# Attention value product: high and low probability halves in one 512-column matmul, with wider staging buffers for the evacuation

A Trainium2 kernel in Tile, reviewed for correctness before it was run.

## The reference

~~~python
import jax, jax.numpy as jnp
from jax import lax
import numpy as np
D_MODEL = 1024
BATCH = 1
SEQ = 1024
DEPTH = 1
CHUNK = 64
Q_BLOCK = 128
CONV_DIM = D_MODEL // 2
CONV_WIDTH = 3
N_HEADS = 8
NOPE_DIM = 64
ROPE_DIM = 32
V_DIM = 64
Q_LORA = 384
KV_LORA = 256
ROPE_THETA = 10000.0
D_FF = 2816
PLE_DIM = 256
EPS = 1e-6
QK_DIM = NOPE_DIM + ROPE_DIM
SPLIT_SIZES = (CONV_DIM, CONV_DIM, CONV_DIM, Q_LORA, KV_LORA, ROPE_DIM, D_MODEL, D_MODEL)
N_IN = CONV_DIM * 3 + Q_LORA + KV_LORA + ROPE_DIM + 2 * D_MODEL
kernel_name = "hybrid_conv_mla_gated_stream_block"
def _rmsnorm(x, g):
    xf = x.astype(jnp.float32)
    y = xf * lax.rsqrt(jnp.mean(xf * xf, axis=-1, keepdims=True) + EPS)
    return (y * g.astype(jnp.float32)).astype(x.dtype)
def _causal_dwconv3(x, w):
    s = x.shape[1]
    xp = jnp.pad(x, ((0, 0), (CONV_WIDTH - 1, 0), (0, 0)))
    return xp[:, 0:s] * w[0] + xp[:, 1:s + 1] * w[1] + xp[:, 2:s + 2] * w[2]
def _rope(x, positions):
    half = ROPE_DIM // 2
    inv = 1.0 / (ROPE_THETA ** (jnp.arange(half, dtype=jnp.float32) * (2.0 / ROPE_DIM)))
    ang = positions.astype(jnp.float32)[..., None] * inv
    cos = jnp.cos(ang)[:, :, None, :]
    sin = jnp.sin(ang)[:, :, None, :]
    xf = x.astype(jnp.float32)
    x1, x2 = xf[..., :half], xf[..., half:]
    return jnp.concatenate([x1 * cos - x2 * sin, x2 * cos + x1 * sin], axis=-1).astype(x.dtype)
def _chunk_causal_attention(q, k, v):
    bsz, s, h, dqk = q.shape
    nblk = s // Q_BLOCK
    scale = dqk ** -0.5
    k_chunk = jnp.arange(s) // CHUNK
    qb = q.reshape(bsz, nblk, Q_BLOCK, h, dqk).transpose(1, 0, 2, 3, 4)
    kf = k.astype(jnp.float32)
    vf = v.astype(jnp.float32)
    neg = jnp.finfo(jnp.float32).min
    def one_block(args):
        qi, bi = args
        q_chunk = (bi * Q_BLOCK + jnp.arange(Q_BLOCK)) // CHUNK
        mask = k_chunk[None, :] <= q_chunk[:, None]
        sc = jnp.einsum('bqhd,bkhd->bhqk', qi.astype(jnp.float32), kf) * scale
        sc = jnp.where(mask[None, None], sc, neg)
        pr = jax.nn.softmax(sc, axis=-1)
        return jnp.einsum('bhqk,bkhd->bqhd', pr, vf)
    out = lax.map(one_block, (qb, jnp.arange(nblk)))
    return out.transpose(1, 0, 2, 3, 4).reshape(bsz, s, h, v.shape[-1]).astype(v.dtype)
def setup_inputs(seed: int = 0) -> dict:
    key = jax.random.key(seed)
    ks = jax.random.split(key, 32)
    L = DEPTH
    f32 = jnp.float32
    def w(k, shape, fan_in):
        return jax.random.normal(k, shape, f32) * (fan_in ** -0.5)
    def gain(k, shape):
        return 1.0 + 0.05 * jax.random.normal(k, shape, f32)
    x = jax.random.normal(ks[0], (BATCH, SEQ, D_MODEL), f32)
    p = jax.random.normal(ks[1], (DEPTH, BATCH, SEQ, PLE_DIM), f32)
    offset = jax.random.randint(ks[2], (BATCH, 1), 0, 4096, dtype=jnp.int32)
    positions = offset + jnp.arange(SEQ, dtype=jnp.int32)[None, :]
    return {
        "x": x,
        "p": p,
        "positions": positions,
        "g_mix_pre": gain(ks[3], (L, D_MODEL)),
        "w_in": w(ks[4], (L, D_MODEL, N_IN), D_MODEL),
        "conv_a_w": w(ks[5], (L, CONV_WIDTH, CONV_DIM), CONV_WIDTH),
        "w_a_out": w(ks[6], (L, CONV_DIM, D_MODEL), CONV_DIM),
        "g_q_lat": gain(ks[7], (L, Q_LORA)),
        "w_q_up": w(ks[8], (L, Q_LORA, N_HEADS * QK_DIM), Q_LORA),
        "g_kv_lat": gain(ks[9], (L, KV_LORA)),
        "w_kv_up": w(ks[10], (L, KV_LORA, N_HEADS * (NOPE_DIM + V_DIM)), KV_LORA),
        "w_b_out": w(ks[11], (L, N_HEADS * V_DIM, D_MODEL), N_HEADS * V_DIM),
        "w_o": w(ks[12], (L, D_MODEL, D_MODEL), D_MODEL),
        "g_mix_post": gain(ks[13], (L, D_MODEL)),
        "g_ffn_pre": gain(ks[14], (L, D_MODEL)),
        "w_ffn_up": w(ks[15], (L, D_MODEL, 2 * D_FF), D_MODEL),
        "conv_ffn_w": w(ks[16], (L, CONV_WIDTH, 2 * D_FF), CONV_WIDTH),
        "b_ffn_conv": 0.01 * jax.random.normal(ks[17], (L, 2 * D_FF), f32),
        "w_ffn_down": w(ks[18], (L, D_FF, D_MODEL), D_FF),
        "g_ffn_post": gain(ks[19], (L, D_MODEL)),
        "w_ple_proj": w(ks[20], (L, PLE_DIM, D_MODEL), PLE_DIM),
        "w_ple_gate": w(ks[21], (L, D_MODEL, D_MODEL), D_MODEL),
        "g_ple_post": gain(ks[22], (L, D_MODEL)),
    }
def reference(x, p, positions, g_mix_pre, w_in, conv_a_w, w_a_out, g_q_lat, w_q_up,
              g_kv_lat, w_kv_up, w_b_out, w_o, g_mix_post, g_ffn_pre, w_ffn_up,
              conv_ffn_w, b_ffn_conv, w_ffn_down, g_ffn_post, w_ple_proj, w_ple_gate,
              g_ple_post):
    bsz, s, _ = x.shape
    split_pts = list(np.cumsum(SPLIT_SIZES)[:-1])
    h = x
    for i in range(DEPTH):
        u = _rmsnorm(h, g_mix_pre[i])
        z = u @ w_in[i]
        a_b, a_c, a_x, q_lat, kv_lat, k_rope, gate_a, gate_b = jnp.split(z, split_pts, axis=-1)
        ya = a_b * _causal_dwconv3(a_c * a_x, conv_a_w[i])
        ya = ya @ w_a_out[i]
        q = (_rmsnorm(q_lat, g_q_lat[i]) @ w_q_up[i]).reshape(bsz, s, N_HEADS, QK_DIM)
        kv = (_rmsnorm(kv_lat, g_kv_lat[i]) @ w_kv_up[i]).reshape(bsz, s, N_HEADS, NOPE_DIM + V_DIM)
        q_nope, q_pe = q[..., :NOPE_DIM], q[..., NOPE_DIM:]
        k_nope, v = kv[..., :NOPE_DIM], kv[..., NOPE_DIM:]
        q_pe = _rope(q_pe, positions)
        k_pe = _rope(k_rope[:, :, None, :], positions)
        q_full = jnp.concatenate([q_nope, q_pe], axis=-1)
        k_full = jnp.concatenate(
            [k_nope, jnp.broadcast_to(k_pe, (bsz, s, N_HEADS, ROPE_DIM))], axis=-1)
        ob = _chunk_causal_attention(q_full, k_full, v).reshape(bsz, s, N_HEADS * V_DIM)
        yb = ob @ w_b_out[i]
        mixed = jax.nn.sigmoid(gate_a) * ya + jax.nn.sigmoid(gate_b) * yb
        h = h + _rmsnorm(mixed @ w_o[i], g_mix_post[i])
        u2 = _rmsnorm(h, g_ffn_pre[i])
        up = _causal_dwconv3(u2 @ w_ffn_up[i], conv_ffn_w[i]) + b_ffn_conv[i]
        f_gate, f_val = up[..., :D_FF], up[..., D_FF:]
        f = (jax.nn.gelu(f_gate, approximate=True) * f_val) @ w_ffn_down[i]
        h = h + _rmsnorm(f, g_ffn_post[i])
        e = p[i] @ w_ple_proj[i]
        g = jax.nn.sigmoid(h @ w_ple_gate[i])
        h = h + _rmsnorm(e * g, g_ple_post[i])
    return h
_drawn_inputs = setup_inputs
def setup_inputs(seed=0):
    import zlib
    import numpy as np
    out = dict(_drawn_inputs(seed))
    spreads = {}
    factors = {'g_q_lat': 8.0, 'g_kv_lat': 8.0, 'b_ffn_conv': 7.772}
    for name, (base, spread) in spreads.items():
        noise = np.random.default_rng([zlib.crc32(name.encode()), seed]).standard_normal(out[name].shape)
        drawn = base * np.exp(spread * noise) if base else spread * noise
        out[name] = __import__('jax').numpy.asarray(drawn.astype(out[name].dtype))
    for name, factor in factors.items():
        out[name] = (out[name] * factor).astype(out[name].dtype)
    return out
~~~

## The kernel before

This version passed the check below.

~~~python
import math
from contextlib import ExitStack
import concourse.bass as bass
import concourse.tile as tile
from concourse import bass_utils, mybir
from concourse._compat import with_exitstack
from concourse.masks import make_identity
F32 = mybir.dt.float32
F32R = mybir.dt.float32r
I32 = mybir.dt.int32
AF = mybir.ActivationFunctionType
ALU = mybir.AluOpType
AX = mybir.AxisListType
P = 128
S = 1024
HALF = 512
D = 1024
NH = 8
EPS = 1e-6
SCALE = 96 ** -0.5
NEG = -3.0e38
MAGIC = 12582912.0
NFF = 22
NSLOT = 51
QUADS = (9, 13, 17, 21, 25, 29, 34, 38)
NBLK = 7
INV_2PI_BITS = 0x28BE60DB9391054A
def _turn_parts(n):
    parts = []
    v = INV_2PI_BITS
    top = 62
    for i in range(n):
        lo = top - 12 * (i + 1)
        parts.append(float((v >> lo) & 0xFFF) * 2.0 ** (lo - 64))
    return parts
COL = {}
_n = 0
for _name, _cnt in (
    ("g_mix_pre", 8), ("g_q_lat", 3), ("g_kv_lat", 2), ("g_mix_post", 8), ("g_ffn_pre", 8),
    ("g_ffn_post", 8), ("g_ple_post", 8), ("conv_a", 12), ("conv_f", 132), ("b_f", 44),
    ("inv", 1), ("sign", 1),
):
    COL[_name] = _n
    _n += _cnt
NVEC = _n
class Ring:
    def __init__(self, items):
        self.items = list(items)
        self.n = 0
    def __call__(self):
        self.n += 1
        return self.items[(self.n - 1) % len(self.items)]
    def become(self, items):
        k = self.n % len(self.items)
        old = self.items[k:] + self.items[:k]
        self.items = [i for i in items if i not in old] + [i for i in old if i in items]
        self.n = 0
@with_exitstack
def kernel_body(
    ctx: ExitStack,
    tc: tile.TileContext,
    x: bass.AP,
    p: bass.AP,
    pos: bass.AP,
    vec: bass.AP,
    w_ple: bass.AP,
    w_in: bass.AP,
    w_aout: bass.AP,
    w_q: bass.AP,
    w_k: bass.AP,
    w_v: bass.AP,
    w_bout: bass.AP,
    w_o: bass.AP,
    w_up: bass.AP,
    w_down: bass.AP,
    w_gate: bass.AP,
    out: bass.AP,
):
    nc = tc.nc
    V, G, A = nc.vector, nc.gpsimd, nc.scalar
    cpool = ctx.enter_context(tc.tile_pool(name="const", bufs=1))
    apool = ctx.enter_context(tc.tile_pool(name="slots", bufs=1, reuse_waits="tile"))
    tiny = ctx.enter_context(tc.tile_pool(name="tiny", bufs=4))
    pspool = ctx.enter_context(tc.tile_pool(name="ps", bufs=1, space=bass.MemoryType.PSUM))
    dram = ctx.enter_context(tc.tile_pool(name="dram", bufs=1, space=bass.MemoryType.DRAM))
    psum = pspool.tile([P, 8 * HALF], F32, name="psum")
    held = [(None, None)] * NSLOT
    quad_of = {b + j: (b, j) for b in QUADS for j in range(4)}
    def slot(i, dt):
        b, j = quad_of.get(i, (i, None))
        if held[b][0] != dt:
            n = S if j is None else 4 * S
            held[b] = (dt, apool.tile([P, n], dt, tag=f"s{b}", name=f"s{b}"))
        t = held[b][1]
        return t if j is None else t[:, j * S : (j + 1) * S]
    def several(slots, dt, h):
        b, j = quad_of[slots[0]]
        slot(slots[0], dt)
        v = held[b][1].rearrange("p (k h n) -> p k h n", k=4, h=2)
        return v[:, j : j + len(slots), h, :]
    def f32(i):
        return slot(i, F32)
    def f32r(i):
        return slot(i, F32R)
    def hs(h):
        return slice(h * HALF, (h + 1) * HALF)
    def single(i, h):
        return f32(i)[:, hs(h)]
    def singles(*slots):
        return [(i, h) for i in slots for h in range(2)]
    def parts(i):
        return f32r(i)[:, hs(0)], f32r(i)[:, hs(1)]
    def f(ap):
        return ap.bitcast(F32)
    def bank(i, n=1):
        return psum[:, i * HALF : (i + n) * HALF]
    vecs = cpool.tile([P, NVEC], F32, name="vecs")
    ones = cpool.tile([P, P], F32, name="ones")
    ident = cpool.tile([P, P], F32, name="ident")
    V.memset(ones, 1.0)
    make_identity(nc, ident)
    def col(name, i=0):
        c = COL[name] + i
        return vecs[:, c : c + 1]
    d_e = dram.tile([8, P, S], F32, name="d_e")
    d_l = dram.tile([6, P, S], F32, name="d_l")
    d_yp = dram.tile([4, P, S], F32, name="d_yp")
    d_ya = dram.tile([8, P, S], F32, name="d_ya")
    d_sg = dram.tile([16, P, S], F32, name="d_sg")
    d_h1 = dram.tile([8, P, S], F32, name="d_h1")
    d_z = dram.tile([NFF, P, S], F32, name="d_z")
    d_f = dram.tile([NFF, P, S], F32, name="d_f")
    d_v = dram.tile([NH, P, 8, P], F32, name="d_v")
    d_trig = dram.tile([2, P, P], F32, name="d_trig")
    wblk = Ring(range(NBLK))
    last = []
    def split(src, hi, lo, eng=None):
        A.copy(hi, src)
        last.append((eng or V).tensor_sub(lo, src, f(hi)))
        return last[-1]
    def block(src, eng=None, dst=None):
        n = src.shape[1]
        hi, lo = parts(wblk() if dst is None else dst)
        split(src, hi[:, :n], lo[:, :n], eng or G)
        return hi, lo
    def wide(src, eng, at=(None, None)):
        hi, lo = (f32r(wblk() if i is None else i) for i in at)
        split(src, hi, lo, eng)
        return [(hi[:, hs(i)], lo[:, hs(i)]) for i in range(2)]
    def load_w(src, raws, cols=1024, dst=(None, None), eng=None):
        raw = f32(raws())
        nc.sync.dma_start(raw[:, :cols], src)
        return [block(raw[:, c : min(c + HALF, cols)], eng, d) for c, d in zip(range(0, cols, HALF), dst)]
    def load_all(w, raws, others):
        where = [None] * NBLK + list(others)
        return [load_w(w[c], raws, dst=where[2 * c : 2 * c + 2]) for c in range(8)]
    def wide_all(w, raws, others):
        where, ws = [None] * NBLK + list(others), []
        for c in range(8):
            raw = f32(raws())
            nc.sync.dma_start(raw, w[c])
            ws.append(wide(raw, V, where[2 * c : 2 * c + 2]))
        return ws
    def linear(out_ps, w, wc, X, half, cs=None, start=True, stop=True):
        n = len(X)
        cs = cs or slice(0, HALF)
        for a, (pw, px) in enumerate(((0, 0), (1, 0), (0, 1))):
            for k in range(n):
                c = wc + k * P
                nc.tensor.matmul(
                    out_ps,
                    w[c // HALF][pw][:, c % HALF : c % HALF + P],
                    X[k][half][px][:, cs],
                    start=start and a == 0 and k == 0,
                    stop=stop and a == 2 and k == n - 1,
                )
    def rstd(acc, dim, sb, rb, n=HALF):
        nb = n // P
        sums, R = bank(sb)[:, :nb], bank(rb)[:, :n]
        for j in range(nb):
            nc.tensor.matmul(
                sums[:, j : j + 1], acc[:, j * P : (j + 1) * P], ones[:, 0:1], start=True, stop=True
            )
        v, t, r = (tiny.tile([P, 4], F32, tag=f"rs_{x}", name=f"rs_{x}")[:, :nb] for x in "vtr")
        V.tensor_scalar(v, sums, 1.0 / dim, EPS, op0=ALU.mult, op1=ALU.add)
        A.activation(t, v, AF.Sqrt)
        V.reciprocal(r, t)
        V.tensor_mul(t, r, r)
        V.tensor_mul(t, t, v)
        V.tensor_scalar(t, t, -0.5, 1.5, op0=ALU.mult, op1=ALU.add)
        V.tensor_mul(r, r, t)
        for j in range(nb):
            nc.tensor.transpose(R[:, j * P : (j + 1) * P], r[:, j : j + 1].to_broadcast([P, P]), ident)
        return R
    def square_sum(acc, src, accs, sqs):
        n = src.shape[1]
        at = (accs if acc is None else sqs)()
        sq = (single(*at) if isinstance(at, tuple) else bank(at))[:, :n]
        A.activation(sq, src, AF.Square)
        if acc is None:
            return sq
        V.tensor_add(acc, acc, sq)
        return acc
    def x_blocks(u, slots):
        names = ("B11", "B21", "B22", "T2", "T3", "T1", "T4")
        where = {n: slots[4 * i : 4 * i + 4] for i, n in enumerate(names)}
        B, ends = {}, {}
        def operand(name, k0, h, n=2):
            B[name] = [parts(i) for i in where[name]]
            if where[name][0] not in quad_of:
                n = 1
            for i in range(0, 4, n):
                if n == 1:
                    ends[name] = split(single(u[k0 + i], h), *B[name][i], V)
                else:
                    to, of = where[name][i : i + n], u[k0 + i : k0 + i + n]
                    ends[name] = split(several(of, F32, h), several(to, F32R, 0), several(to, F32R, 1), V)
        def first():
            operand("B11", 0, 0)
            operand("B21", 4, 0)
        def sub(dst, a, b):
            d, a_, b_ = (several(u[k : k + 4], F32, h) for k, h in (dst, a, b))
            return V.tensor_sub(d, a_, b_)
        def second():
            b11, b12, b21, b22 = (0, 0), (0, 1), (4, 0), (4, 1)
            operand("B22", 4, 1)
            sub(b11, b12, b11)
            sub(b12, b22, b12)
            sub(b22, b22, b11)
            operand("T2", 4, 1)
            ends["sum"] = sub(b21, b21, b22)
        def third(w=None):
            with ExitStack() as after:
                for i in (ends["sum"], ends["T2"], *([w["end"]] if w else [])):
                    after.enter_context(tc.issue_after(i.ins))
                operand("T3", 0, 1)
                operand("T1", 0, 0)
                operand("T4", 4, 0)
            return ends["T4"].ins
        return B, first, second, third
    def prod(pt, w, blk):
        for a, (pw, px) in enumerate(((0, 0), (1, 0), (0, 1))):
            for k in range(4):
                nc.tensor.matmul(
                    pt, w[pw][:, k * P : (k + 1) * P], blk[k][px],
                    start=a == 0 and k == 0, stop=a == 2 and k == 3,
                )
    def first_row(src, B, raws, banks, d11, m1, add=False):
        raw = f32(raws())
        nc.sync.dma_start(raw, src)
        w = wide(raw, V)
        b1, b2 = bank(banks()), bank(banks())
        prod(b1, w[0], B["B11"])
        A.copy(m1, b1)
        prod(b2, w[1], B["B21"])
        if add:
            V.tensor_add(d11, d11, b2)
        else:
            A.copy(d11, b2)
    def weights(src0, src1, raws, early=False, who=(V, G, G, G)):
        r0, r1 = f32(raws()), f32(raws())
        nc.sync.dma_start(r1, src1)
        nc.sync.dma_start(r0, src0)
        a11, a12, a21, a22 = r0[:, hs(0)], r0[:, hs(1)], r1[:, hs(0)], r1[:, hs(1)]
        w = {}
        if not early:
            w["A11"], w["A12"] = wide(r0, who[0])
        w["A22"] = block(a22, who[1])
        who[2].tensor_add(a22, a21, a22)
        w["S3 made"] = who[3].tensor_sub(a21, a11, a21)
        V.tensor_sub(a11, a22, a11)
        V.tensor_sub(a12, a12, a11)
        w["S2"], w["S4"] = wide(r0, V)
        w["S3"], w["S1"] = wide(r1, V)
        w["end"] = last[-1]
        return w
    def pair(w, B, banks, out0, out1, hooks=(), add=None):
        d11, d12, d21, d22 = out0[:, hs(0)], out0[:, hs(1)], out1[:, hs(0)], out1[:, hs(1)]
        half = add == "half"
        add = None if half else add
        def times(a, b):
            pt = bank(banks())
            prod(pt, w[a], B[b])
            return pt
        m1, u3 = (d12, d22 if half else d21) if add is None else add
        u2 = m1
        if "A11" in w:
            A.copy(m1, times("A11", "B11"))
            V.tensor_add(d11, times("A12", "B21"), m1)
        else:
            with tc.issue_after(w["S3 made"].ins):
                G.tensor_add(d11, d11, m1)
        V.tensor_add(u2, times("S2", "T2"), m1)
        V.tensor_add(u3, times("S3", "T3"), u2)
        if half:
            G.tensor_add(d21, d21, u3)
        if add is not None:
            for d, u_ in ((d22, u3), (d21, u3), (d12, u2)):
                G.tensor_add(d, d, u_)
        pt = times("S1", "T1")
        for hook in hooks[:1]:
            hook()
        V.tensor_add(d22, u3 if add is None else d22, pt)
        V.tensor_add(d12, d12, pt)
        V.tensor_add(d21, d21, times("A22", "T4"))
        pt = times("S4", "B22")
        for hook in hooks[1:]:
            hook()
        V.tensor_add(d12, d12, pt)
    raws = Ring([7, 8, 42, 43])
    mm = Ring(range(6))
    SS, RB = 6, 7
    u = [*range(38, 42), *range(34, 38)]
    ps, rw = [f32(raws()) for _ in range(2)], [f32(raws()) for _ in range(2)]
    pX = [[None, None] for _ in range(2)]
    wple = [[None, None] for _ in range(2)]
    def load_p(h):
        for k in range(2):
            nc.sync.dma_start(ps[k][:, hs(h)], p[k * P : (k + 1) * P, hs(h)])
    def load_wple(c, i):
        nc.sync.dma_start(rw[c][:, hs(i)], w_ple[c][:, hs(i)])
    def load_x(h, ks):
        for k in ks:
            nc.sync.dma_start(single(u[k], h), x[k * P : (k + 1) * P, hs(h)])
    def split_p(h):
        for k in range(2):
            pX[k][h] = parts(21 + 2 * h + k)
            split(ps[k][:, hs(h)], *pX[k][h], V)
    load_p(0)
    load_wple(0, 0)
    A.dma_start(vecs, vec)
    load_x(0, range(4))
    load_wple(0, 1)
    load_x(0, range(4, 8))
    load_p(1)
    for i in range(2):
        load_wple(1, i)
    load_x(1, range(8))
    split_p(0)
    for i in range(2):
        wple[0][i] = block(rw[0][:, hs(i)], V if i == 0 else G)
    split_p(1)
    for i in range(2):
        wple[1][i] = block(rw[1][:, hs(i)], G)
    sqs, accs = Ring(singles(44)), Ring(singles(45))
    es = Ring(range(29, 33))
    B, first, second, third = x_blocks(u, [*range(9, 33), *range(38, 42)])
    for h in range(2):
        acc = None
        for k in range(8):
            acc = square_sum(acc, single(u[k], h), accs, sqs)
        R = rstd(acc, D, SS, RB)
        for k in range(8):
            t = single(u[k], h)
            V.scalar_tensor_tensor(t, t, col("g_mix_pre", k), R, op0=ALU.mult, op1=ALU.mult)
        if h == 0:
            first()
        e_ = [f32(es()) for _ in range(4)]
        for hh in range(2):
            for i in range(4):
                pt = bank(mm())
                linear(pt, wple[h], i * 2 * P, pX, hh)
                A.copy(e_[i][:, hs(hh)], pt)
        for i in range(4):
            A.dma_start(d_e[4 * h + i], e_[i])
    wblk.become([*range(NBLK), 33, 50])
    def gate_weights(i, early=False, who=(V, G, G, G)):
        return weights(w_in[17 + 2 * i], w_in[18 + 2 * i], raws, early, who)
    def gate_pair(i, o, o2, early=False, hooks=(), w=None):
        pair(w or gate_weights(i, early), B, mm, f32(o), f32(o2), hooks)
        for j, o_ in enumerate((o, o2)):
            for h in range(2):
                A.activation(single(o_, h), single(o_, h), AF.Sigmoid)
            A.dma_start(d_sg[2 * i + j], f32(o_))
    early, spilled = [47, 48, 45, 49], (0, 1, 6, 7)
    for n, i in enumerate([*spilled, *range(2, 6)]):
        o = f32(early[n % 4])
        first_row(w_in[17 + 2 * i], B, raws, mm, o[:, hs(0)], o[:, hs(1)])
        if i in spilled:
            nc.sync.dma_start(d_z[i], o)
    second()
    w = gate_weights(2, True, (V, V, V, V))
    behind = third(w)
    others = Ring([44, 46])
    def spilled_pair(i, o, hooks=()):
        nc.sync.dma_start(f32(o), d_z[i])
        gate_pair(i, o, others(), True, hooks)
    for n, i in enumerate(range(2, 6)):
        if n:
            with tc.issue_after(behind):
                w = gate_weights(i, True, (V, V, V, V) if n == 1 else (V, G, G, G))
        gate_pair(i, early[n], others(), True, w=w)
    for i in range(2):
        spilled_pair(i, early[i])
    def rotary_tables():
        tb = iter(range(11))
        def tt():
            i = next(tb)
            return f32(36 + i // 8)[:, (i % 8) * P : (i % 8 + 1) * P]
        posi = tt().bitcast(I32)
        A.dma_start(posi, pos)
        ang, ahr, al, r1, big, small, y, sn, cs = (tt() for _ in range(9))
        V.tensor_copy(ang, posi)
        V.tensor_scalar_mul(ang, ang, col("inv"))
        ah = tiny.tile([P, P], F32R, name="ah", bufs=1)
        V.tensor_copy(ah, ang)
        V.tensor_copy(ahr, f(ah))
        V.tensor_sub(al, ang, ahr)
        c = _turn_parts(5)
        def frac_of(dst, a, part):
            V.tensor_scalar(r1, a, part, MAGIC, op0=ALU.mult, op1=ALU.add)
            V.tensor_scalar(r1, r1, MAGIC, None, op0=ALU.subtract)
            V.scalar_tensor_tensor(dst, a, part, r1, op0=ALU.mult, op1=ALU.subtract)
        def frac(t_):
            V.tensor_scalar(r1, t_, MAGIC, MAGIC, op0=ALU.add, op1=ALU.subtract)
            V.tensor_sub(t_, t_, r1)
        frac_of(big, ahr, c[0])
        frac(big)
        for a, part in ((ahr, c[1]), (al, c[0])):
            frac_of(y, a, part)
            V.tensor_add(big, big, y)
        frac(big)
        frac_of(small, ahr, c[2])
        frac_of(y, al, c[1])
        V.tensor_add(small, small, y)
        for a, part in ((al, c[2]), (ahr, c[3]), (al, c[3]), (ahr, c[4])):
            V.scalar_tensor_tensor(small, a, part, small, op0=ALU.mult, op1=ALU.add)
        V.tensor_add(big, big, small)
        frac(big)
        V.tensor_scalar(y, big, -1.0, None, op0=ALU.mult)
        V.tensor_max(y, y, big)
        V.tensor_scalar(y, y, -1.0, 0.25, op0=ALU.mult, op1=ALU.add)
        V.tensor_scalar(big, big, 0.49999997, -0.49999997, op0=ALU.min, op1=ALU.max)
        A.activation(sn, big, AF.Sin, scale=2.0 * math.pi)
        A.activation(cs, y, AF.Sin, scale=2.0 * math.pi)
        A.dma_start(d_trig[0], cs)
        A.dma_start(d_trig[1], sn)
    def conv3(dst, src, ws, bias=None):
        w0, w1, w2 = ws
        if bias is None:
            A.activation(dst, src, AF.Copy, scale=w2)
        else:
            A.activation(dst, src, AF.Identity, bias=bias, scale=w2)
        for i, w in ((1, w1), (2, w0)):
            V.scalar_tensor_tensor(dst[:, i:], src[:, : S - i], w, dst[:, i:], op0=ALU.mult, op1=ALU.add)
    for g in range(2):
        ys = [34, 35]
        v, e = f32(47), f32(48)
        for j in range(2):
            ct = 2 * g + j
            pair(weights(w_in[4 + ct], w_in[8 + ct], raws), B, mm, v, e)
            V.tensor_mul(v, v, e)
            conv3(f32(ys[j]), v, [col("conv_a", ct * 3 + i) for i in range(3)])
        if g == 0:
            rotary_tables()
        pair(weights(w_in[2 * g], w_in[2 * g + 1], raws), B, mm, v, e)
        for j, z in ((1, e), (0, v)):
            V.tensor_mul(f32(ys[j]), f32(ys[j]), z)
            A.dma_start(d_yp[2 * g + j], f32(ys[j]))
    outs = Ring([47, 48, 34])
    Rs = {}
    for grp, dim, pairs in (("kv", 256, ((3, 4),)), ("q", 384, ((0, 1), (2, 5)))):
        acc = [None, None]
        for k0, k1 in pairs:
            o = outs(), outs()
            w1 = w_in[12 + k1] if k1 < 5 else w_in[33]
            pair(weights(w_in[12 + k0], w1, raws), B, mm, f32(o[0]), f32(o[1]))
            for k, o_ in zip((k0, k1), o):
                A.dma_start(d_l[k], f32(o_))
                if k < 5:
                    for h in range(2):
                        acc[h] = square_sum(acc[h], single(o_, h), accs, sqs)
        for h in range(2):
            R = rstd(acc[h], dim, SS, RB)
            Rs[grp, h] = single(35 if grp == "kv" else 36, h)
            A.copy(Rs[grp, h], R)
    outs = Ring([47, 48, 34, 44])
    yX = [[None, None] for _ in range(4)]
    w_ao = []
    def mixer_in():
        for k, i in enumerate(range(9, 13)):
            nc.sync.dma_start(f32(i), d_yp[k])
        for k, i in enumerate(range(9, 13)):
            for h in range(2):
                yX[k][h] = parts((25 if h == 0 else 29) + k)
                split(single(i, h), *yX[k][h], V if h else G)
    def mixer_load():
        w_ao.append(load_w(w_aout[len(w_ao)], raws))
    others = outs
    for i in (6, 7):
        spilled_pair(i, outs(), (mixer_in, mixer_load) if i == 7 else ())
    raws = Ring([7, 8])
    wblk.become(range(NBLK))
    lraw = Ring([46, 45, 47])
    lops = Ring([*range(9, 17), 48, 49])
    sas = Ring([40, 41])
    vss = Ring([17, 18])
    lX = [[None, None] for _ in range(5)]
    T = [f32(34), f32(37)]
    qfs, wqs = Ring(singles(45)), Ring([47, 44])
    Qs = Ring([19, 20, 17, 18])
    KE = [[21], [22]]
    KO = [[23, 46], [24]]
    def mixer_out(ft, h):
        pt = bank(mm())
        linear(pt, w_ao[ft // 2], (ft % 2) * 4 * P, yX, h)
        V.tensor_mul(sa[-1][:, hs(h)], sa[-1][:, hs(h)], pt)
        if h:
            A.dma_start(d_ya[ft], sa[-1])
    def latent(k, grp, g, i):
        l = f32(lraw())
        nc.sync.dma_start(l, d_l[k])
        for h in range(2):
            t = l[:, hs(h)]
            V.scalar_tensor_tensor(t, t, col(g, i), Rs[grp, h], op0=ALU.mult, op1=ALU.mult)
            lX[k][h] = parts(lops())
            split(t, *lX[k][h], G)
    def rotary_key():
        trig, kr = f32(38), f32(39)
        for g in range(8):
            src = d_trig[g // 2 % 2].rearrange("(b f) c -> f b c", f=16)
            nc.sync.dma_start(trig[g * 16 : (g + 1) * 16, :].rearrange("f (b c) -> f b c", b=8), src)
        nc.sync.dma_start(kr, d_l[5])
        V.tensor_scalar_mul(trig, trig, col("sign"))
        V.tensor_mul(kr, kr, trig)
        for odd, t in enumerate(T):
            a, z = (0, 64) if odd else (64, 0)
            V.tensor_scalar_mul(t[a : a + 64], trig[a : a + 64], SCALE)
            G.memset(t[z : z + 64], SCALE)
        for a in range(0, P, 64):
            A.copy(trig[a : a + 32], kr[a + 32 : a + 64])
            A.copy(trig[a + 32 : a + 64], kr[a : a + 32])
        G.tensor_add(kr, kr, trig)
        for slots, a in ((KE, 64), (KO, 0)):
            for h in range(2):
                for i in slots[h]:
                    hi, lo = parts(i)
                    split(kr[a : a + 64, hs(h)], hi[a : a + 64], lo[a : a + 64])
    def value(tt_):
        pt = bank(mm())
        h, o = tt_ // 4, (tt_ % 4) * P
        n = 0
        for part, pw in ((0, 0), (0, 1), (1, 0)):
            for k in range(2):
                nc.tensor.matmul(
                    pt, lX[3 + k][h][part][:, o : o + P], wv[k][pw], start=n == 0, stop=n == 5,
                )
                n += 1
        vs = f32r(vss()).rearrange("p (a b d) -> p a b d", b=2, d=P)
        src = pt.rearrange("p (a b d) -> p a b d", b=2, d=64)
        for i, (hi_, lo_) in enumerate(((0, 64), (64, 0))):
            split(src[:, :, i, :], vs[:, :, i, hi_ : hi_ + 64], vs[:, :, i, lo_ : lo_ + 64])
        nc.sync.dma_start(
            d_v[:, :, tt_, :].rearrange("h p d -> p h d"), f(vs.rearrange("p a b d -> p (a b) d"))
        )
    wq = {}
    def query_load(hd):
        if hd < NH:
            raw = single(7, hd % 2)[:, :384]
            nc.sync.dma_start(raw, w_q[hd])
            wq[hd] = [block(raw, None, wqs())]
    def query(hd, h, banks):
        if hd == NH:
            return
        pt = bank(banks())
        linear(pt, wq[hd], 0, lX[0:3], h)
        t = single(*qfs())
        V.tensor_mul(t, pt, T[hd % 2][:, hs(h)])
        q = Qs()
        split(t, *parts(q), G)
        Q[hd, h] = q
    def key(pr, h, banks):
        if pr == NH // 2:
            return
        pt = bank(banks())
        linear(pt, wk, pr * 2 * P, lX[3:5], h)
        for odd, slots in enumerate((KE[h], KO[h])):
            i = slots[pr % len(slots)]
            a = 64 * odd
            hi, lo = parts(i)
            split(pt[a : a + 64], hi[a : a + 64], lo[a : a + 64])
            K[2 * pr + odd, h] = i
    Q, K = {}, {}
    for k in (3, 4):
        latent(k, "kv", "g_kv_lat", k - 3)
    wv = load_w(w_v, raws, dst=(44, 45))
    sa = []
    extra = {
        2: lambda: [latent(k, "q", "g_q_lat", k) for k in range(3)],
        4: rotary_key,
        13: lambda: key(0, 0, mm),
        14: lambda: [query(0, h, mm) for h in range(2)],
    }
    extra.update({5 + t: (lambda t=t: value(t)) for t in range(8)})
    for n in range(16):
        if n % 4 == 0 and n < 12:
            mixer_load()
        if n % 2 == 0:
            sa.append(f32(sas()))
            nc.sync.dma_start(sa[-1], d_sg[n // 2])
        mixer_out(n // 2, n % 2)
        if n == 3:
            wk = load_w(w_k, raws, dst=(50, 33))
        if n == 11:
            query_load(0)
        if n in extra:
            extra[n]()
    oX = [[None, None] for _ in range(4)]
    mX = [[None, None] for _ in range(8)]
    oslots = range(25, 33)
    zt = [parts(42), parts(43)]
    vts = Ring([0, 1])
    prr = Ring([5, 8, 38, 39, 40, 41])
    tts = Ring([4, 2, 3, 6])
    ops = Ring(singles(35) + [(36, 0)])
    obs = Ring([f32(36)[:, HALF + i * 256 : HALF + (i + 1) * 256] for i in range(2)])
    sbk, tpb, pob = Ring(range(4)), Ring([4, 5, 6]), Ring([7])
    for pair_ in zt:
        for t in pair_:
            G.memset(f(t[:, 256:384]), 0.0)
    def scores(hd, b):
        prs = []
        for i in (2 * b, 2 * b + 1):
            n = P * (i + 1)
            if n > HALF and sbk.n % 2:
                sbk()
            st_ = bank(sbk(), 2 if n > HALF else 1)
            if n > HALF:
                sbk()
            h, o = i // 4, (i % 4) * P
            q = parts(Q[hd, h])
            for part_q, part_k in ((0, 0), (0, 1), (1, 0)):
                for kh in range((n + HALF - 1) // HALF):
                    lo_ = kh * HALF
                    w_ = max(min(n - lo_, HALF), 256)
                    nc.tensor.matmul(
                        st_[:, lo_ : lo_ + w_],
                        q[part_q][:, o : o + P],
                        parts(K[hd, kh])[part_k][:, 0:w_],
                        start=part_q == 0 and part_k == 0,
                        stop=part_q == 1,
                    )
            V.memset(st_[0:64, n - 64 : n], NEG)
            nm, sm, ri = (tiny.tile([P, 1], F32, tag=x_, name=x_) for x_ in ("nm", "sm", "ri"))
            V.reduce_max(nm, st_[:, 0:n], axis=AX.X, negate=True)
            pr = f32(prr())
            A.activation(pr[:, 0:n], st_[:, 0:n], AF.Exp, bias=nm, accum_out=sm)
            V.reciprocal(ri, sm)
            (V if n <= 256 else G).tensor_scalar(pr[:, 0:n], pr[:, 0:n], ri, 1.0, op0=ALU.mult, op1=ALU.mult)
            prs.append(pr)
        return prs
    def weighted(hd, b, prs, vt, o):
        po = bank(pob())
        def times_v(kp, th, tl):
            for kk in range(2):
                kt = 2 * kp + kk
                for t_, part in ((th, 0), (tl, 1)):
                    nc.tensor.matmul(
                        po[:, 0:256], vt[:, kt, :], t_[:, kk * 256 : (kk + 1) * 256],
                        start=kt == 0 and part == 0, stop=kt == 2 * b + 1 and part == 1,
                    )
        for kp in range(b + 1):
            pt = bank(tpb())
            for kk in range(2):
                kt = 2 * kp + kk
                for qi in range(2):
                    c0 = (kk * 2 + qi) * P
                    if kt <= 2 * b + qi:
                        nc.tensor.transpose(pt[:, c0 : c0 + P], prs[qi][:, kt * P : (kt + 1) * P], ident)
            if kp == b:
                th, tl = zt[b % 2]
                split(pt[:, 0:256], th[:, 0:256], tl[:, 0:256])
                split(pt[:, 384:512], th[:, 384:512], tl[:, 384:512])
            else:
                th, tl = parts(tts())
                split(pt, th, tl)
            if kp:
                times_v(kp - 1, *z)
            z = th, tl
        times_v(b, *z)
        oh = obs()
        a, z = (64, 0) if hd % 2 else (0, 64)
        A.copy(oh[a : a + 64], po[z : z + 64, 0:256])
        V.tensor_add(o[b // 2][a : a + 64, (b % 2) * 256 : (b % 2 + 1) * 256], po[a : a + 64, 0:256], oh[a : a + 64])
    steps = [(hd, b) for hd in range(NH) for b in range(4)]
    nxt = scores(0, 0)
    for n, (hd, b) in enumerate(steps):
        if b == 0:
            query_load(hd + 1)
            vt = f32r(vts()).rearrange("p (t d) -> p t d", d=P)
            nc.sync.dma_start(f(vt), d_v[hd])
            if hd % 2 == 0:
                key(hd // 2, 1, tpb)
                opair = [single(*ops()) for h in range(2)]
        prs, nxt = nxt, scores(*steps[n + 1]) if n + 1 < len(steps) else None
        if b == 1 and hd % 2:
            key((hd + 1) // 2, 0, tpb)
        if b in (1, 2):
            query(hd + 1, b - 1, tpb)
        weighted(hd, b, prs, vt, opair)
        if b == 3 and hd % 2:
            for h in range(2):
                oX[hd // 2][h] = parts(oslots[hd - 1 + h])
                split(opair[h], *oX[hd // 2][h])
    mm = Ring(range(4))
    mg = Ring(range(42, 51))
    for ft in range(8):
        if ft % 2 == 0:
            w = load_w(w_bout[ft // 2], raws)
        ya, sb = f32(mg()), f32(mg())
        nc.sync.dma_start(ya, d_ya[ft])
        nc.sync.dma_start(sb, d_sg[8 + ft])
        for h in range(2):
            ya_, sb_ = ya[:, hs(h)], sb[:, hs(h)]
            pt = bank(mm())
            linear(pt, w, (ft % 2) * 4 * P, oX, h)
            V.tensor_mul(sb_, sb_, pt)
            V.tensor_add(ya_, ya_, sb_)
            mX[ft][h] = parts(9 + 8 * h + ft)
            split(ya_, *mX[ft][h])
    u = [*range(38, 42), *range(34, 38)]
    wos = load_all(w_o, raws, range(25, 34))
    sqs, accs, accs2 = Ring([5, 6]), Ring(singles(47)), Ring(singles(49))
    xrs = Ring(singles(42, 43))
    sbk, rbk = Ring([4]), Ring([7])
    B, first, second, third = x_blocks(u, [*range(9, 33), *range(38, 42)])
    for h in range(2):
        acc = None
        for ft in range(8):
            pt = bank(mm())
            linear(pt, wos[ft], 0, mX, h)
            A.copy(single(u[ft], h), pt)
            acc = square_sum(acc, pt, accs, sqs)
        R = rstd(acc, D, sbk(), rbk())
        acc = None
        for k in range(8):
            xr = single(*xrs())
            nc.sync.dma_start(xr, x[k * P : (k + 1) * P, hs(h)])
            y = single(u[k], h)
            V.scalar_tensor_tensor(y, y, col("g_mix_post", k), R, op0=ALU.mult, op1=ALU.mult)
            G.tensor_add(y, y, xr)
            nc.sync.dma_start(d_h1[k, :, hs(h)], y)
            acc = square_sum(acc, y, accs2, sqs)
        R = rstd(acc, D, sbk(), rbk())
        for k in range(8):
            y = single(u[k], h)
            V.scalar_tensor_tensor(y, y, col("g_ffn_pre", k), R, op0=ALU.mult, op1=ALU.mult)
        if h == 0:
            first()
        else:
            second()
    wblk.become([*range(NBLK), 45, 50])
    free = [48, 49, 34, 35, 36, 37]
    tps = Ring([4, 6])
    order = [*range(16, NFF), *range(16)]
    rows = [order[n] for n in (1, 3, 5, 7, 8, 10, 11, 13, 14, 16, 18, 20)]
    early = dict(zip(rows[:4], (44, 33, 46, 47)))
    spilled = rows[4:]
    for n, j in enumerate([*spilled, *early]):
        z0 = f32([*early.values()][n % 4])
        first_row(w_up[j], B, raws, mm, z0[:, hs(0)], z0[:, hs(1)])
        if j in spilled:
            nc.sync.dma_start(d_z[j], z0)
    raws = Ring([42, 43, 7, 8])
    mm = Ring(range(4))
    def up_weights(j):
        return weights(w_up[j], w_up[NFF + j], raws, j in rows, (V, V, V, V) if j in order[:2] else (G, G, G, G))
    w = up_weights(order[0])
    behind = third(w)
    def up(j, w):
        z0 = early[j] if j in early else free.pop(0)
        if j in spilled:
            nc.sync.dma_start(f32(z0), d_z[j])
        z1 = free.pop(0)
        pair(w, B, mm, f32(z0), f32(z1))
        return j, z0, z1
    def gated(j, z0, z1, fo=None):
        cv = []
        for z, ti in ((z0, j), (z1, NFF + j)):
            t = bank(tps(), 2)
            conv3(t, f32(z), [col("conv_f", ti * 3 + i) for i in range(3)], col("b_f", ti))
            cv.append(t)
        fo = fo or free.pop(0)
        A.activation(f32(fo), cv[0], AF.Gelu_apprx_tanh)
        V.tensor_mul(f32(fo), f32(fo), cv[1])
        nc.sync.dma_start(d_f[j], f32(fo))
        free.extend([z0, z1, fo])
    before = up(order[0], w)
    for j in order[1:]:
        with tc.issue_after(behind):
            w = up_weights(j)
        now = up(j, w)
        gated(*before)
        before = now
    extra = [i for i in free if i not in quad_of][:2]
    free = [i for i in free if i not in extra]
    yacc = [*free[:6], *before[1:]]
    extra = [42, 43, *extra]
    def tail_tiles(h, slots, fraw, after=None):
        fX = [[None, None] for _ in range(6)]
        for k in range(6):
            raw = single(*fraw())
            nc.sync.dma_start(raw, d_f[16 + k, :, hs(h)])
            fX[k][h] = parts(slots[k])
            with tc.issue_after(after) if after else ExitStack():
                split(raw, *fX[k][h], V)
        return fX
    def down(fX, h, o, w16, w20):
        pt = bank(mm())
        linear(pt, w16, (o % 2) * HALF, fX[:4], h, stop=False)
        linear(pt, w20, (o % 4) * 256, fX[4:], h, start=False)
        y = single(yacc[o], h)
        if h:
            V.tensor_add(y, y, pt)
        else:
            A.copy(y, pt)
    def tail_weights(c):
        raw = f32(raws())
        nc.sync.dma_start(raw, w_down[c])
        return wide(raw, V)
    def down_tail(fX, h, hooks={}):
        for o in range(8):
            if o % 4 == 0:
                w20 = tail_weights(20 + o // 4)
            if o % 2 == 0:
                w16 = tail_weights(16 + o // 2)
            down(fX, h, o, w16, w20)
            hooks.get(o, lambda: None)()
    plans = (
        (range(29, 33), range(38, 42), [9, 17, 13, 25, 21, 0, 29]),
        (range(38, 42), range(9, 13), [17, 21, 25, 0, 29, 13, 38]),
    )
    def blocks_of(g):
        u = [*plans[g][0], *plans[g][1]]
        for k in range(8):
            nc.sync.dma_start(f32(u[k]), d_f[8 * g + k])
        starts = plans[g][2]
        return x_blocks(u, [i for a in starts for i in (range(a, a + 4) if a else extra)])
    fX = tail_tiles(0, [*range(21, 25), *extra[2:]], Ring(singles(*yacc[2:5])))
    B, first, second, third = blocks_of(0)
    first()
    down_tail(fX, 0, {3: lambda: gated(*before, fo=before[2])})
    splits = last[-1]
    wblk.become(range(NBLK))
    m1s = [single(*i) for i in singles(45, 50)]
    u3s = singles(12)
    mm = Ring(range(6))
    ends = {}
    for g in range(2):
        if g:
            B, first, second, third = blocks_of(1)
            first()
        raws = Ring([7, 8] if g else [7, 8, 45, 50])
        for i in range(4):
            d11 = single(yacc[2 * i], 0)
            first_row(w_down[8 * g + 2 * i], B, raws, mm, d11, m1s[i] if g else single(yacc[2 * i], 1), True)
        def down_weights(i):
            return weights(w_down[8 * g + 2 * i], w_down[8 * g + 2 * i + 1], raws, True, (V, V, V, V))
        w = down_weights(0)
        with ExitStack() if g else tc.issue_after(splits.ins):
            second()
        third(w if g == 0 else None)
        raws = Ring([10, 11, 7, 8] if g else [45, 50, 7, 8])
        for i in range(4):
            if i:
                w = down_weights(i)
            ends[i] = w["end"].ins
            pair(
                w, B, mm, f32(yacc[2 * i]), f32(yacc[2 * i + 1]),
                add=(m1s[i], single(*u3s[i % 2])) if g else "half",
            )
    fX = tail_tiles(1, [*range(17, 23)], Ring(singles(9)), ends[3])
    hrs = Ring(singles(12, 9))
    sqs, accs = Ring([6, 7]), Ring(singles(50))
    hX = [[None, None] for _ in range(8)]
    h_ends = {}
    hslots = [*range(29, 33), *range(13, 17)], range(17, 25)
    SS, RB = 6, 7
    def second_residual(h):
        acc = None
        for k in range(8):
            acc = square_sum(acc, single(yacc[k], h), accs, sqs)
        R = rstd(acc, D, SS, RB)
        for k in range(8):
            hr = single(*hrs())
            nc.sync.dma_start(hr, d_h1[k, :, hs(h)])
            y = single(yacc[k], h)
            V.scalar_tensor_tensor(y, y, col("g_ffn_post", k), R, op0=ALU.mult, op1=ALU.mult)
            (G if k % 2 else V).tensor_add(hr, hr, y)
            hX[k][h] = parts(hslots[h][k])
            end = split(hr, *hX[k][h], V if k % 2 else G)
            if k == 6:
                h_ends[h] = end.ins
    second_residual(0)
    down_tail(fX, 1)
    second_residual(1)
    mm, sqs = Ring(range(4)), Ring([4, 5])
    sbk, rbk = Ring([6]), Ring([7])
    ers, ors = Ring(singles(10, 11)), Ring(singles(42, 12, 9, 7, 8))
    wgs = wide_all(w_gate, raws, [*range(25, 29), 43, *range(38, 42)])
    for h, o, n in ((0, 0, 512), (1, 0, 256), (1, 256, 256)):
        acc = None
        cs = slice(o, o + n)
        base = h * HALF + o
        for ft in range(8):
            er = single(*ers())[:, :n]
            nc.sync.dma_start(er, d_e[ft, :, base : base + n])
            pt = bank(mm())[:, :n]
            linear(pt, wgs[ft], 0, hX, h, cs)
            g_ = single(yacc[ft], h)[:, cs]
            A.activation(g_, pt, AF.Sigmoid)
            V.tensor_mul(g_, g_, er)
            acc = square_sum(acc, g_, accs, sqs)
        R = rstd(acc, D, sbk(), rbk(), n)
        for k in range(8):
            o_ = single(*ors())[:, :n]
            g_ = single(yacc[k], h)[:, cs]
            hi, lo = hX[k][h]
            with tc.issue_after(h_ends[h]):
                G.tensor_add(o_, f(hi[:, cs]), f(lo[:, cs]))
            V.scalar_tensor_tensor(g_, g_, col("g_ple_post", k), R, op0=ALU.mult, op1=ALU.mult)
            (G if k in (0, 2, 4) else V).tensor_add(o_, o_, g_)
            (nc.sync if k % 2 else A).dma_start(out[k * P : (k + 1) * P, base : base + n], o_)
_INV_FREQ_BITS = [
    0x3F800000, 0x3F0FF59A, 0x3EA1E89B, 0x3E361887, 0x3DCCCCCD, 0x3D6655C2, 0x3D0186E3, 0x3C91AD39,
    0x3C23D70A, 0x3BB8449C, 0x3B4F3E38, 0x3AE91528, 0x3A83126F, 0x3A136A16, 0x39A5CB60, 0x393A7753,
]
def _layout(inputs):
    import numpy as np
    a = {k: np.asarray(v) for k, v in inputs.items()}
    def blocks(w, per):
        K, Fo = w.shape
        t = w.reshape(K // P, P, Fo // P // per, per, P).transpose(2, 1, 3, 0, 4)
        return np.ascontiguousarray(t).reshape(Fo // P // per, P, per * K)
    def cols(v):
        return v.reshape(-1, P).T
    def cols3(w):
        return w.reshape(3, -1, P).transpose(2, 1, 0).reshape(P, -1)
    def swapped(w):
        return np.concatenate([w, w[..., 16:], w[..., :16]], axis=-1)
    w_in = a["w_in"][0]
    w_q = a["w_q_up"][0].reshape(384, 8, 96)
    nope, rot = w_q[:, :, :64], swapped(w_q[:, :, 64:])
    w_q = np.concatenate(
        [np.concatenate([(nope, rot), (rot, nope)][i % 2], axis=2)[:, i] for i in range(8)], axis=1
    )
    w_kv = a["w_kv_up"][0].reshape(256, 8, 128)
    down = a["w_ffn_down"][0]
    w_kr = np.tile(swapped(w_in[:, 2176:2208]), 2)
    inv = np.array(_INV_FREQ_BITS, np.uint32).view(np.float32)
    sign = np.array([1.0] * 32 + [-1.0] * 16 + [1.0] * 16, np.float32)
    vec = np.concatenate(
        [
            cols(a["g_mix_pre"][0]), cols(a["g_q_lat"][0]), cols(a["g_kv_lat"][0]), cols(a["g_mix_post"][0]),
            cols(a["g_ffn_pre"][0]), cols(a["g_ffn_post"][0]), cols(a["g_ple_post"][0]),
            cols3(a["conv_a_w"][0]), cols3(a["conv_ffn_w"][0]), cols(a["b_ffn_conv"][0]),
            np.tile(inv, 8)[:, None], np.tile(sign, 2)[:, None],
        ],
        axis=1,
    )
    return {
        "x": a["x"][0].T,
        "p": a["p"][0, 0].T,
        "pos": np.repeat(a["positions"].reshape(8, P), 16, axis=0),
        "vec": vec,
        "w_ple": blocks(a["w_ple_proj"][0], 4),
        "w_in": np.concatenate([blocks(w_in[:, :2176], 1), blocks(w_in[:, 2208:], 1), blocks(w_kr, 1)], axis=0),
        "w_aout": blocks(a["w_a_out"][0], 2),
        "w_q": blocks(w_q, 1),
        "w_k": blocks(w_kv[:, :, :64].reshape(256, 512), 4)[0],
        "w_v": w_kv[:, :, 64:].reshape(2, P, 512).transpose(1, 0, 2).reshape(P, 1024),
        "w_bout": blocks(a["w_b_out"][0], 2),
        "w_o": blocks(a["w_o"][0], 1),
        "w_up": blocks(a["w_ffn_up"][0], 1),
        "w_down": np.concatenate(
            [blocks(down[:1024], 1), blocks(down[1024:2048], 1), blocks(down[2048:2560], 2), blocks(down[2560:], 4)],
            axis=0,
        ),
        "w_gate": blocks(a["w_ple_gate"][0], 1),
    }
_INS = [
    "x", "p", "pos", "vec", "w_ple", "w_in", "w_aout", "w_q", "w_k", "w_v", "w_bout", "w_o",
    "w_up", "w_down", "w_gate",
]
_OUTS = [((1024, 1024), "float32")]
def kernel(**inputs):
    import numpy as _np
    import concourse.bacc as _bacc
    import concourse.tile as _tile
    from concourse import mybir as _mybir
    from concourse.bass_utils import run_bass_kernel_spmd as _run
    inputs = _layout(inputs)
    nc = _bacc.Bacc("TRN2", target_bir_lowering=False, num_devices=1)
    arrays, args = {}, []
    for name in _INS:
        a = _np.ascontiguousarray(inputs[name])
        arrays[f"in_{name}_dram"] = a
        args.append(nc.dram_tensor(f"in_{name}_dram", a.shape, _mybir.dt.from_np(a.dtype), kind="ExternalInput").ap())
    for i, (shape, dtype) in enumerate(_OUTS):
        dt = _mybir.dt.from_np(_np.dtype(dtype))
        args.append(nc.dram_tensor(f"out_{i}_dram", shape, dt, kind="ExternalOutput").ap())
    with _tile.TileContext(nc, schedule_with_timeline_sim=True) as tc:
        kernel_body(tc, *args)
    r = _run(nc, [arrays], core_ids=[0])
    got = r.results[0]["out_0_dram"]
    return _np.ascontiguousarray(got.T).reshape(1, 1024, 1024)
~~~

## The change

The weighted sum over values ran two 256-column matmuls per key tile, one for the high part of the transposed probabilities and one for the low part. The change feeds both parts through a single matmul whose moving operand is a `[P, 2, 256]` view of the whole slot, so the stationary `vt[:, kt, :]` is used once per key tile and `po` fills a whole PSUM bank. The evacuation then folds the two partition halves on ScalarE and VectorE into a 512-wide staging buffer, and GpSimd adds the two column halves into the output. The staging ring becomes two half slots, `single(36, 1)` and `single(50, 1)`.

~~~diff
--- before.py
+++ after.py
@@ -607,14 +607,15 @@
             extra[n]()
     oX = [[None, None] for _ in range(4)]
     mX = [[None, None] for _ in range(8)]
     oslots = range(25, 33)
-    zt = [parts(42), parts(43)]
+    zt_slots = 42, 43
+    zt = [parts(i) for i in zt_slots]
     vts = Ring([0, 1])
     prr = Ring([5, 8, 38, 39, 40, 41])
     tts = Ring([4, 2, 3, 6])
     ops = Ring(singles(35) + [(36, 0)])
-    obs = Ring([f32(36)[:, HALF + i * 256 : HALF + (i + 1) * 256] for i in range(2)])
+    obs = Ring([single(36, 1), single(50, 1)])
     sbk, tpb, pob = Ring(range(4)), Ring([4, 5, 6]), Ring([7])
     for pair_ in zt:
         for t in pair_:
             G.memset(f(t[:, 256:384]), 0.0)
@@ -650,16 +651,16 @@
             prs.append(pr)
         return prs
     def weighted(hd, b, prs, vt, o):
         po = bank(pob())
-        def times_v(kp, th, tl):
+        def times_v(kp, t_):
             for kk in range(2):
                 kt = 2 * kp + kk
-                for t_, part in ((th, 0), (tl, 1)):
-                    nc.tensor.matmul(
-                        po[:, 0:256], vt[:, kt, :], t_[:, kk * 256 : (kk + 1) * 256],
-                        start=kt == 0 and part == 0, stop=kt == 2 * b + 1 and part == 1,
-                    )
+                nc.tensor.matmul(
+                    po.rearrange("p (t c) -> p t c", t=2), vt[:, kt, :],
+                    t_.rearrange("p (t c) -> p t c", t=2)[:, :, kk * 256 : (kk + 1) * 256],
+                    start=kt == 0, stop=kt == 2 * b + 1,
+                )
         for kp in range(b + 1):
             pt = bank(tpb())
             for kk in range(2):
                 kt = 2 * kp + kk
@@ -667,22 +668,27 @@
                     c0 = (kk * 2 + qi) * P
                     if kt <= 2 * b + qi:
                         nc.tensor.transpose(pt[:, c0 : c0 + P], prs[qi][:, kt * P : (kt + 1) * P], ident)
             if kp == b:
+                t_ = f32r(zt_slots[b % 2])
                 th, tl = zt[b % 2]
                 split(pt[:, 0:256], th[:, 0:256], tl[:, 0:256])
                 split(pt[:, 384:512], th[:, 384:512], tl[:, 384:512])
             else:
-                th, tl = parts(tts())
+                i = tts()
+                t_, (th, tl) = f32r(i), parts(i)
                 split(pt, th, tl)
             if kp:
-                times_v(kp - 1, *z)
-            z = th, tl
-        times_v(b, *z)
+                times_v(kp - 1, z)
+            z = t_
+        times_v(b, z)
         oh = obs()
         a, z = (64, 0) if hd % 2 else (0, 64)
-        A.copy(oh[a : a + 64], po[z : z + 64, 0:256])
-        V.tensor_add(o[b // 2][a : a + 64, (b % 2) * 256 : (b % 2 + 1) * 256], po[a : a + 64, 0:256], oh[a : a + 64])
+        A.copy(oh[a : a + 64], po[z : z + 64])
+        V.tensor_add(oh[a : a + 64], oh[a : a + 64], po[a : a + 64])
+        G.tensor_add(
+            o[b // 2][a : a + 64, (b % 2) * 256 : (b % 2 + 1) * 256], oh[a : a + 64, 0:256], oh[a : a + 64, 256:512]
+        )
     steps = [(hd, b) for hd in range(NH) for b in range(4)]
     nxt = scores(0, 0)
     for n, (hd, b) in enumerate(steps):
         if b == 0:
~~~

## The check

The check is the build for the chip, then a run in the instruction-level simulator with its race detector on. The run must end, and the outputs must be finite and agree with the reference within bounds. The ways it can end:

A. it passes
B. a data race: two accesses to the same memory (SBUF, PSUM or DRAM) that nothing orders, a PSUM bank conflict among them
C. a semaphore race: a wait that different increments can meet, or an increment or clear that is not ordered with a wait and can change what the wait sees
D. deadlock or hang: instructions wait on each other for ever, whether the build finds the cycle, the simulator stops, or the run times out
E. NaN or inf turns up in an output or on the way
F. wrong values: finite, but they differ from the reference by more than the check allows
G. a read of memory that was never written or still holds another tile's data, or an access out of bounds
H. the build refuses the kernel: no space, an operand or instruction that the hardware rules do not allow, or a check of the builder such as low-precision accumulation
I. the chip stops the program with an error

## The review, before the run

**Matmul shapes (safe).** `f32r(i)` is 1024 columns with high in 0:512 and low in 512:1024, so `"p (t c) -> p t c", t=2` gives c=512. The slice `kk * 256 : (kk + 1) * 256` yields `[128, 2, 256]`, which matches `po.rearrange(..., t=2)`. That is 512 fp32 columns, exactly one bank, within the one-bank limit of the Trainium skill's "PSUM — Partial Sum Buffer".

**Accumulation (safe).** `start=kt == 0` now covers the whole bank once, and each later kt adds to both halves. Bank 7 holds only this group.

**Uninitialised reads (safe).** For `kp < b` all four transposes are issued and the whole of `pt` is split. For `kp == b`, columns 0:256 and 384:512 are written in both parts, and 256:384 of both was zeroed by `G.memset(f(t[:, 256:384]), 0.0)`. Slots 42 and 43 stay F32R through the loop, so `f32r(zt_slots[b % 2])` returns the same tile.

**Evacuation (safe in itself).** `A.copy(oh[a : a + 64], po[z : z + 64])` uses the partition shift that was there before. `V.tensor_add` has one PSUM input. `G.tensor_add` touches only SBUF. The sum of four quarters equals the old result up to rounding order.

**Slot 36 (safe).** `ops` uses only `(36, 0)`, and `Rs["q", 1]` in `(36, 1)` is consumed before attention. The dtype is F32 throughout.

**Slot 50 (least trust).** `wk = load_w(w_k, raws, dst=(50, 33))` puts the first 512 columns of the key weights into `parts(50)`, an F32R tile. In `key`, `wc = pr * 2 * P`, so pr 0 and 1 read `wk[0]`, which is slot 50. pr 2 and 3 read slot 33.

Inside the attention loop, `key(0, 1)` runs at (hd 0, b 0), `key(1, 0)` at (1, 1) and `key(1, 1)` at (2, 0). All three read `wk[0]`.

`single(50, 1)` calls `slot(50, F32)`. `held[50]` is F32R, so a second tile with tag `s50` is made in a pool with `bufs=1`. It gets the slot at its first write, which is the second `obs()`: the `A.copy` of step (0, 1). That write must wait until the old tile is released, hence until every reader of `wk[0]` is done, `key(1, 0)` and `key(1, 1)` included.

The question is whether those readers can run ahead of that copy. With `tpb` cycling banks 4, 5, 6 and `tts` cycling slots 4, 2, 3, 6:

- (0,0): key takes bank 4, kp0 takes 5.
- (0,1): query takes 6, kp0 takes 4 (slot 4), kp1 takes 5 (`zt[1]`). The copy to slot 50 waits.
- (0,2): query takes 6, kp0 takes 4 (slot 2), kp1 takes 5 (slot 3), kp2 takes 6 (`zt[0]`). Its `times_v` needs bank 7, which the stuck copy still has to read, so none of them run.
- (0,3): kp0 takes 4 (slot 6), kp1 takes 5 (slot 4), kp2 takes 6 and slot 2. Slot 2 is still to be read by the stuck `times_v` of (0,2), so this split cannot run and bank 6 stays occupied. kp3 takes 4.
- (1,0): kp0 takes 5.
- (1,1): `key(1, 0, tpb)` takes bank 6 and must wait for that split.

The cycle closes. The copy at (0,1) waits for the `wk[0]` release, which waits for `key(1, 0)`. That waits for bank 6's split at (0,3), which waits for `times_v` at (0,2), which waits for bank 7 and so for the copy at (0,1). Reordering cannot break it, because each edge is a data or slot dependency. The build should report this slot deadlock before any simulation.

The old `obs` lived wholly in slot 36, so nothing contended with `wk`. If the release ignored later readers, the outcome would instead be a read of another tile's bytes or wrong keys for heads 2 and 3. Release depends on all accessors, so that is unlikely.

Chances: A 4%, B 1%, C 1%, D 85%, E 1%, F 2%, G 4%, H 2%, I 0%.

Forecast: D

## The result

The version deadlocked.

~~~text
DeadlockException: Deadlock detected!
Tile s43_4772 (needed by I-4774, InstDMACopy from kernel.py::718) is waiting for a slot of tag 's43' (without tag= or offset=, a tile's tag is its name) of pool 'slots' (bufs=1); all of that tag's slots are held by s43_2907.
Tile s42_4771 (needed by I-4773, InstDMACopy from kernel.py::717) is waiting for a slot of tag 's42' (without tag= or offset=, a tile's tag is its name) of pool 'slots' (bufs=1); all of that tag's slots are held by s42_2906.
Tile s44_4807 (needed by I-4808, InstDMACopy from kernel.py::717) is waiting for a slot of tag 's44' (without tag= or offset=, a tile's tag is its name) of pool 'slots' (bufs=1); all of that tag's slots are held by s44_2474.
Tile s46_4847 (needed by I-4849, InstDMACopy from kernel.py::717) is waiting for a slot of tag 's46' (without tag= or offset=, a tile's tag is its name) of pool 'slots' (bufs=1); all of that tag's slots are held by s46_2616.
Tile s47_4848 (needed by I-4850, InstDMACopy from kernel.py::718) is waiting for a slot of tag 's47' (without tag= or offset=, a tile's tag is its name) of pool 'slots' (bufs=1); all of that tag's slots are held by s47_2791.
Tile s48_4883 (needed by I-4885, InstDMACopy from kernel.py::717) is waiting for a slot of tag 's48' (without tag= or offset=, a tile's tag is its name) of pool 'slots' (bufs=1); all of that tag's slots are held by s48_2545.
Tile s49_4884 (needed by I-4886, InstDMACopy from kernel.py::718) is waiting for a slot of tag 's49' (without tag= or offset=, a tile's tag is its name) of pool 'slots' (bufs=1); all of that tag's slots are held by s49_2549.
Tile s50_2908 (needed by I-3041, InstTensorCopy from kernel.py::686) is waiting for a slot of tag 's50' (without tag= or offset=, a tile's tag is its name) of pool 'slots' (bufs=1); all of that tag's slots are held by s50_358.
If the tiles on a line above must be live at the same time, raise bufs= for their tag or give some of them another tag.
  line 1008, in kernel: with _tile.TileContext(nc, schedule_with_timeline_sim=True) as tc:
~~~

## The repair

A later version passed the same check. Against the failing version:

~~~diff
--- before.py
+++ after.py
@@ -613,8 +613,8 @@
     vts = Ring([0, 1])
     prr = Ring([5, 8, 38, 39, 40, 41])
     tts = Ring([4, 2, 3, 6])
-    ops = Ring(singles(35) + [(36, 0)])
-    obs = Ring([single(36, 1), single(50, 1)])
+    ops = Ring(singles(35))
+    obs = Ring([single(*i) for i in singles(36)])
     sbk, tpb, pob = Ring(range(4)), Ring([4, 5, 6]), Ring([7])
     for pair_ in zt:
         for t in pair_:
~~~

## Why

**The fault.** One item in the changed ring causes it: `obs = Ring([single(36, 1), single(50, 1)])`. Slot 50 was not free at that point.

`wk = load_w(w_k, raws, dst=(50, 33))` leaves the high and low parts of key-weight columns 0:512 in an F32R tile of slot 50. `single(50, 1)` asks for F32. `held[50]` does not match, so `slot` makes a second tile with tag `s50`. That is `s50_2908`, numbered directly after the `zt` tiles `s42_2906` and `s43_2907`, as in the code. No F32 tile of slot 50 is made between its first F32R use in the `wblk` ring and this line, so the holder `s50_358` is the F32R tile that contains `wk[0]`.

**Code order.** The ring alternates. Step (0,0) takes slot 36, and step (0,1) takes slot 50. The first write to the new tile is therefore `A.copy(oh[a : a + 64], po[z : z + 64])` at step (0,1), which fits I-3041, an InstTensorCopy from line 686. The old tile is read after that. `key` uses `wc = pr * 2 * P`, so `key(1, 0)` at step (1,1) and `key(1, 1)` at step (2,0) still read `wk[0]`. The waiter comes before the holder's last readers, and the holder is released only when all of its accessors are done.

**Why those readers cannot run first.**
- The step (0,1) copy reads bank 7, the only bank of `pob`. The `times_v` matmuls of step (0,2) write bank 7 and so wait for the copy.
- Those matmuls are the readers of `tts` slot 2. The kp=2 split of step (0,3) writes slot 2 again, so it waits for them.
- That split reads bank 6. Counting the `tpb` ring from step (0,0), `key(1, 0)` at step (1,1) also takes bank 6, so it waits for the split.
- The release of `s50_358` waits for `key(1, 0)`, and the copy waits for the release.

The cycle closes, and the build reports it.

**The other seven lines of the message.** They are consequences. Their waiters are DMA copies from lines 717 and 718, the loads of `ya` and `sb` after the attention loop. They want slots 42, 43, 44, 46, 47, 48 and 49, whose holders are tiles of the value, latent and attention work before them in code. Only the `s50` line has a waiter that precedes readers of its holder.

**The repair.** `obs = Ring([single(*i) for i in singles(36)])` keeps both staging buffers in slot 36. That slot is already F32, so no new tile is made and nothing competes with `wk`. The next F32 use of slot 50 is then `mg`, after the loop, behind every `key` in code order.

`ops = Ring(singles(35))` is the necessary other half. With `(36, 0)` still in `ops`, the staging copies would overwrite an output pair while it is being collected. Each output pair now takes the same two half slots of slot 35, where before the pairs rotated over three half slots. Each pair is split at `b == 3` of the odd head before the next pair's writes in code order.

This is a cure and does not merely silence the check: the live key weights are no longer asked to give up their slot. The combined matmul, the `zt_slots` lines and the new evacuation stayed as they were, and the repaired version passed.

**Not settled.** The message lists slot waits and does not print the cycle. The bank and slot chain above is counted from the code. Other chains, for example through `key(1, 1)`, may also close.

## On a chip

The build stops, so nothing reaches a chip. By the code alone, if slot 50 were handed over anyway, the copies and sums into `single(50, 1)` would overwrite the low part of `wk[0]`, and `key(1, 0)` and `key(1, 1)` would give wrong keys for heads 2 and 3; this was not run.

## The review in hindsight

The forecast D was right, and for the right cause. The deciding step was to ask what slot 50 still held: "pr 0 and 1 read `wk[0]`, which is slot 50", together with "`held[50]` is F32R, so a second tile with tag `s50` is made in a pool with `bufs=1`". It then placed the first write at step (0,1) and the last readers at (1,1) and (2,0).

It did not stop at the overlap. It counted banks and `tts` slots to show that the later readers really depend on the stuck copy, which is what separates a long wait from a deadlock. The tool's `s50` line names the same slot and a copy as the waiter. The message does not list the intermediate edges, so the counted chain is supported by the code rather than printed by the tool. The review holds no real flaw.

## What to carry to other kernels

When a change borrows a half slot for staging, find every reader of what the whole slot holds, including operands that were captured earlier and are read later through a saved view. In a pool with `bufs=1`, asking for the slot under another dtype may make a new tile, which must wait for the last reader of the old one. If any such reader comes later in code, count banks and buffers to see whether it depends on the new tile's first write. In a deadlock message with many lines, look for the line whose waiter comes before the holder's last readers; the others may only be queued behind it.
